# A change to a kernel

A Trainium2 kernel in Tile for eight cores. Each change is traced through the code before it is run; then its result is given, and at the end why.

## The inputs

From the reference program:

~~~python
D_MODEL = 2048
BATCH = 1
SEQ = 256
DEPTH = 2
CHUNK = 64
N_MIXERS = 2
D_FF = 4 * D_MODEL
NORM_EPS = 1e-6
HGRN_EXPAND = 128
HGRN_HEADS = D_MODEL // HGRN_EXPAND
HGRN_DF = HGRN_HEADS * HGRN_EXPAND
HGRN_DV = D_MODEL // HGRN_HEADS
GLA_HEADS = 4
GLA_KEY_DIM = D_MODEL // 2
GLA_VALUE_DIM = D_MODEL
GLA_DK = GLA_KEY_DIM // GLA_HEADS
GLA_DV = GLA_VALUE_DIM // GLA_HEADS
GLA_GATE_RANK = 16
GLA_GATE_NORMALIZER = 16.0
N_HGRN_LAYERS = (DEPTH + 1) // 2
N_GLA_LAYERS = DEPTH // 2
kernel_name = "hybrid_hgrn2_gla_sqrelu_sandwich"
_drawn_inputs = setup_float32
def setup_float32(seed: int = 0) -> dict:
    key = jax.random.key(0)
    ks = jax.random.split(key, 20)
    nrm = lambda k, shape, s: jax.random.normal(k, shape, jnp.float32) * s
    gain = lambda k, shape: 1.0 + 0.02 * jax.random.normal(k, shape, jnp.float32)
    hgrn_in = 3 * HGRN_DF + D_MODEL
    gla_in = 2 * GLA_KEY_DIM + 2 * GLA_VALUE_DIM + GLA_GATE_RANK
    return {
        "x": jax.random.normal(ks[0], (BATCH, SEQ, D_MODEL), jnp.float32),
        "norm_mix_pre": gain(ks[1], (DEPTH, D_MODEL)),
        "norm_mix_post": gain(ks[2], (DEPTH, D_MODEL)),
        "norm_mlp_pre": gain(ks[3], (DEPTH, D_MODEL)),
        "norm_mlp_post": gain(ks[4], (DEPTH, D_MODEL)),
        "hgrn_w_in": nrm(ks[5], (N_HGRN_LAYERS, D_MODEL, hgrn_in), D_MODEL ** -0.5),
        "hgrn_lb_logits": nrm(ks[6], (DEPTH + 1, HGRN_DF), 0.1),
        "hgrn_norm": gain(ks[7], (N_HGRN_LAYERS, HGRN_DV)),
        "hgrn_w_out": nrm(ks[8], (N_HGRN_LAYERS, D_MODEL, D_MODEL), D_MODEL ** -0.5),
        "gla_w_in": nrm(ks[9], (N_GLA_LAYERS, D_MODEL, gla_in), D_MODEL ** -0.5),
        "gla_w_gk": nrm(ks[10], (N_GLA_LAYERS, GLA_GATE_RANK, GLA_KEY_DIM), GLA_GATE_RANK ** -0.5),
        "gla_b_gk": nrm(ks[11], (N_GLA_LAYERS, GLA_KEY_DIM), 0.1),
        "gla_norm": gain(ks[12], (N_GLA_LAYERS, GLA_DV)),
        "gla_w_out": nrm(ks[13], (N_GLA_LAYERS, D_MODEL, D_MODEL), D_MODEL ** -0.5),
        "mlp_w_up": nrm(ks[14], (DEPTH, D_MODEL, D_FF), D_MODEL ** -0.5),
        "mlp_w_down": nrm(ks[15], (DEPTH, D_FF, D_MODEL), D_FF ** -0.5),
    }
def setup_float32(seed=0):
    import zlib
    import numpy as np
    out = dict(_drawn_inputs(seed))
    spreads = {}
    factors = {'norm_mlp_pre': 2.724,
     'norm_mlp_post': 3.076,
     'hgrn_lb_logits': 6.56,
     'gla_norm': 44.984,
     'norm_mix_post': 2.803,
     'hgrn_norm': 2.83,
     'gla_b_gk': 3.546}
    for name, (base, spread) in spreads.items():
        noise = np.random.default_rng([zlib.crc32(name.encode()), seed]).standard_normal(out[name].shape)
        drawn = base * np.exp(spread * noise) if base else spread * noise
        out[name] = __import__('jax').numpy.asarray(drawn.astype(out[name].dtype))
    for name, factor in factors.items():
        out[name] = (out[name] * factor).astype(out[name].dtype)
    return out
def setup_inputs():
    return {k: jnp.asarray(v).astype(jnp.bfloat16) for k, v in setup_float32(0).items()}
~~~

## The kernel

This version passes the check below.

~~~python
import math
import numpy as np
import ml_dtypes
import concourse.bass as bass
import concourse.tile as tile
from concourse.masks import make_identity
from concourse import mybir
ALL = ("core_a", "core_b", "hbm")
F32 = mybir.dt.float32
BF16 = mybir.dt.bfloat16
A = mybir.AluOpType
ACT = mybir.ActivationFunctionType
ET = mybir.EngineType
D = 2048
KT = 16
KP = 17
EPS = 1e-6
GROUPS = [list(range(8))]
LEVELS = [1, 2, 4, 8, 16, 32, 64]
CLIP = -40.0
def input_shard_spec():
    return {
        "hgrn_lb_logits": (None, ALL),
        "hgrn_w_out": (None, ALL, None),
        "gla_w_gk": (None, None, ("core_a", "core_b")),
        "gla_b_gk": (None, ("core_a", "core_b")),
        "gla_norm": (None, "hbm"),
        "gla_w_out": (None, ALL, None),
        "mlp_w_up": (None, None, ALL),
        "mlp_w_down": (None, ALL, None),
    }
def _masks():
    t = np.arange(128)
    m = np.zeros((128, 7, 64), np.float32)
    for li, s in enumerate(LEVELS):
        odd = t[(t // s) % 2 == 1]
        for c, i in enumerate(odd):
            j = t[(t // (2 * s) == i // (2 * s)) & ((t // s) % 2 == 0)]
            m[j, li, c] = 1.0
    return m.reshape(128, 448).astype(ml_dtypes.bfloat16)
class K:
    pass
def kernel(tc, ins, outs):
    nc = tc.nc
    out = outs[0]
    pid_sp = nc.sync.partition_id()
    pid_pool = nc.gpsimd.partition_id()
    nc.scalar.preload_act_table_set("natural_log_exp_and_others")
    import contextlib
    es = contextlib.ExitStack()
    with es:
        P = es.enter_context(tc.sbuf_pool(name="persist", bufs=1))
        W = es.enter_context(tc.tile_pool(name="wts", bufs=1))
        T = es.enter_context(tc.tile_pool(name="tmp", bufs=2))
        PS = es.enter_context(tc.psum_pool(name="psum", bufs=1))
        es.enter_context(tc.manual_schedule(engines={ET.PE, ET.SP}))
        def mm_bank(name="mm"):
            return PS.tile([128, 512], F32, name=name, tag="mm", bufs=4)
        def att_bank(name="att"):
            return PS.tile([128, 512], F32, name=name, tag="att", bufs=3)
        def st_bank(name="st"):
            return PS.tile([128, 512], F32, name=name, tag="st", bufs=1)
        def order(inst, dep):
            info = mybir.DependencyInfo(mybir.DependencyClass.NoSync, mybir.DependencyReason.DATA)
            tc.add_manual_dep(inst.ins, dep.ins.name, info, reason="order")
        zero = P.tile([128, 512], BF16, name="zero")
        nc.vector.memset(zero[:], 0.0)
        def warm(n):
            wb = att_bank("warm")
            for _ in range(n):
                nc.tensor.matmul(wb[:], lhsT=zero[:, 0:128], rhs=zero[:], start=True, stop=True, skip_group_check=True)
        warm(14)
        x = ins["x"]
        xin = []
        def load_x(hf):
            t = W.tile([128, D], BF16, name=f"xin{hf}", tag=f"dn_{hf}")
            nc.sync.dma_start(out=t[:], in_=x[0, hf * 128:(hf + 1) * 128, :])
            xin.append(t)
        load_x(0)
        identb = P.tile([128, 128], BF16, name="identb")
        make_identity(nc, identb[:])
        nw = P.tile([128, 128], BF16, name="nw")
        misc = P.tile([128, 128], BF16, name="misc")
        nc.vector.memset(misc[:], 0.0)
        keys = ("norm_mix_pre", "norm_mix_post", "norm_mlp_pre", "norm_mlp_post")
        def load_norm(eng, n):
            eng.dma_start(out=nw[n * 32:(n + 1) * 32, :], in_=ins[keys[n]][:, :].rearrange("l (k p) -> (l k) p", p=128))
        load_norm(nc.sync, 0)
        nc.gpsimd.dma_start(out=misc[0:6, :], in_=ins["hgrn_lb_logits"][:, :].rearrange("l (h p) -> (l h) p", p=128))
        nc.gpsimd.dma_start(out=misc[6:7, :], in_=ins["hgrn_norm"][:, :])
        nc.gpsimd.dma_start(out=misc[7:9, :], in_=ins["gla_norm"][:, :].rearrange("o (h p) -> (o h) p", p=128))
        nc.gpsimd.dma_start(out=misc[9:11, :], in_=ins["gla_b_gk"][:, :].rearrange("o (h p) -> (o h) p", p=128))
        for n in range(1, 4):
            load_norm(nc.gpsimd, n)
        masks_d = nc.inline_tensor(_masks(), name="lvl_masks")
        masks = P.tile([128, 448], BF16, name="masks")
        nc.gpsimd.dma_start(out=masks[:], in_=masks_d[:])
        wgk = P.tile([128, 256], BF16, name="wgk")
        nc.vector.memset(wgk[:], 0.0)
        nc.gpsimd.dma_start(out=wgk[0:16, :], in_=ins["gla_w_gk"][0, :, :])
        ident = P.tile([128, 128], F32, name="ident")
        nc.gpsimd.tensor_copy(ident[:], identb[:])
        ones = P.tile([128, 128], F32, name="ones")
        nc.vector.memset(ones[:], 1.0)
        onesb = P.tile([128, 128], BF16, name="onesb")
        nc.vector.memset(onesb[:], 1.0)
        epst = P.tile([128, 1], F32, name="epst")
        nc.vector.memset(epst[:], EPS)
        c40 = P.tile([128, 1], F32, name="c40")
        nc.vector.memset(c40[:], -CLIP)
        def col_w(wt, base_cols, npieces, name, slot, ncols=256, off=None, L=None):
            ap = wt[0, :, :].rearrange("(k p) f -> p k f", p=128)
            t = W.tile([128, KT, ncols], BF16, name=name, tag=slot)
            step = KT // npieces
            for i in range(npieces):
                src = ap[:, i * step:(i + 1) * step, off if off is not None else bass.ds(base_cols, ncols)]
                if L is None:
                    nc.sync.dma_start(out=t[:, i * step:(i + 1) * step, :], in_=src)
                else:
                    L.add(t[:, i * step:(i + 1) * step, :], src)
            return t
        def after(insts, dep):
            if dep is None:
                return
            info = mybir.DependencyInfo(mybir.DependencyClass.Sync, mybir.DependencyReason.DATA)
            for i in insts:
                tc.add_manual_dep(i.ins, dep.ins.name, info, reason="dma turn")
        wi = ins["hgrn_w_in"]
        w1 = {}
        for key, base in (("f", 2048), ("q", 0), ("v", 4096), ("g", 6144)):
            w1[key] = col_w(wi, pid_sp * 256 + base, 4 if key == "f" else 2, f"w1{key}", f"in_{key}")
            if key == "f":
                load_x(1)
        class Loads:
            def __init__(self):
                self.q = []
            def add(self, dst, src):
                self.q.append((dst, src))
            def go(self, n, dep=None):
                for dst, src in self.q[:n]:
                    after([nc.sync.dma_start(out=dst, in_=src)], dep)
                self.q = self.q[n:]
        def load_out(L, wt, name):
            t = W.tile([128, 2, D], BF16, name=name, tag="wout")
            L.add(t[:], wt[0, :, :].rearrange("(k p) f -> p k f", p=128))
            return t
        def load_up(L, l):
            tiles = []
            ap = ins["mlp_w_up"][l, :, :].rearrange("(k p) f -> p k f", p=128)
            for j in range(4):
                t = W.tile([128, 4, 1024], BF16, name=f"up{l}_{j}", tag=f"up_{j}")
                for h in range(2):
                    L.add(t[:, 2 * h:2 * h + 2, :], ap[:, j * 4 + 2 * h:j * 4 + 2 * h + 2, :])
                tiles.append(t)
            return tiles
        def load_down(L, l):
            tiles = []
            ap = ins["mlp_w_down"][l, :, :].rearrange("(k p) f -> p k f", p=128)
            for j in range(4):
                t = W.tile([128, 8, 512], BF16, name=f"dn{l}_{j}", tag=f"dn_{j}")
                for h in range(2):
                    L.add(t[:, 4 * h:4 * h + 4, :], ap[:, 4 * h:4 * h + 4, j * 512:(j + 1) * 512])
                tiles.append(t)
            return tiles
        WN = P.tile([128, 128], F32, name="WN")
        MS = P.tile([128, 16], F32, name="MS")
        Hs = [P.tile([128, KT, 16], F32, name=f"H{hf}") for hf in range(2)]
        def wn(n, l):
            return WN[:, n * 32 + l * 16:n * 32 + (l + 1) * 16]
        ptm = PS.tile([128, 1024], BF16, name="ptm", tag="st", bufs=1)
        nc.tensor.transpose(ptm[:, 0:32], nw[0:32, :], identb[0:32, 0:32])
        WA = P.tile([128, 32], F32, name="WA")
        with tc.high_priority():
            wa_copy = nc.vector.tensor_copy(WA[:], ptm[:, 0:32])
        def late_consts():
            pt = PS.tile([128, 1024], BF16, name="ptc", tag="st", bufs=1)
            nc.tensor.transpose(pt[:, 128:256], misc[:], identb[:])
            nc.vector.tensor_copy(MS[:], pt[:, 128:144])
            lg = MS[:, 0:6].rearrange("p (l h) -> p h l", h=2)
            nc.vector.tensor_reduce(mx[:], lg, axis=mybir.AxisListType.X, op=A.max)
            nc.vector.tensor_tensor(le[:], lg, mx[:].unsqueeze(2).broadcast_to([128, 2, 3]), op=A.subtract)
            nc.scalar.activation(le[:], le[:], ACT.Exp)
            nc.vector.tensor_reduce(lsum[:], le[:], axis=mybir.AxisListType.X, op=A.add)
            nc.vector.reciprocal(lsum[:], lsum[:])
            nc.vector.tensor_tensor(lb[:], le[:, :, 0], lsum[:], op=A.mult)
            nc.vector.tensor_scalar(oml[:], lb[:], -1.0, 1.0, op0=A.mult, op1=A.add)
        def late_weights():
            pt = PS.tile([128, 1024], BF16, name="ptw", tag="st", bufs=1)
            nc.tensor.transpose(pt[:, 0:128], nw[:], identb[:])
            nc.vector.tensor_copy(WN[:], pt[:, 0:128])
            for l in range(2):
                nc.gpsimd.tensor_tensor(WW[:, l * 16:(l + 1) * 16], wn(1, l), wn(2, l), op=A.mult)
        WW = P.tile([128, 32], F32, name="WW")
        lb = P.tile([128, 2], F32, name="lb")
        oml = P.tile([128, 2], F32, name="oml")
        mx = P.tile([128, 2], F32, name="mx")
        le = P.tile([128, 2, 3], F32, name="le")
        lsum = P.tile([128, 2], F32, name="lsum")
        def power(o, i, scale, p):
            l = T.tile([128, 256], F32, name="rsl", tag="rsl")
            n = 1
            for d in i.shape[1:]:
                n *= d
            lv = l[:, 0:n]
            if len(i.shape) == 3:
                lv = lv.rearrange("p (a b) -> p a b", b=i.shape[2])
            nc.scalar.activation(lv, i, ACT.Ln, bias=epst[:], scale=scale)
            return nc.scalar.activation(o, lv, ACT.Exp, scale=p)
        def rsqrt(o, i, scale):
            return power(o, i, scale, -0.5)
        hn0 = []
        def x_norm(hf):
            xt = xin[hf]
            ss = T.tile([128, 2], F32, name=f"xss{hf}")
            jk = W.tile([128, 2048], F32, name=f"xjunk{hf}", tag=["dn_2", "up_2"][hf])
            junk, junk2 = jk[:, 0:1024], jk[:, 1024:2048]
            i1 = nc.scalar.activation(junk, xt[:, 0:1024], ACT.Square, accum_out=ss[:, 0:1])
            if hf == 0:
                nc.vector.scalar_tensor_tensor(junk2, xt[:, 1024:2048], 1.0, xt[:, 1024:2048], op0=A.mult, op1=A.mult, accum_out=ss[:, 1:2])
            else:
                i2 = nc.scalar.activation(junk2, xt[:, 1024:2048], ACT.Square, accum_out=ss[:, 1:2])
                order(i1, ini.ea)
                order(i2, ini.ea)
            s1 = T.tile([128, 1], F32, name=f"xs1{hf}")
            i3 = nc.vector.tensor_tensor(s1[:], ss[:, 0:1], ss[:, 1:2], op=A.add)
            if hf == 1:
                order(i3, ini.ev)
            rs = T.tile([128, 1], F32, name=f"xrs{hf}")
            rsqrt(rs[:], s1[:], 1.0 / D)
            dg = T.tile([128, 128], BF16, name="xdiag", tag="xdiag")
            nc.vector.tensor_scalar(dg[:], identb[:], rs[:], None, op0=A.mult)
            return dg
        def x_flip(hf, dg):
            hn = P.tile([128, KP, 128], BF16, name=f"hn0_{hf}")
            for g in range(4):
                pb = mm_bank("ptx")
                for k in range(4):
                    kt = g * 4 + k
                    nc.tensor.matmul(pb[:, k * 128:(k + 1) * 128], lhsT=xin[hf][:, kt * 128:(kt + 1) * 128], rhs=dg[:], start=True, stop=True, skip_group_check=True)
                if g != 1:
                    ini.ev = nc.vector.tensor_tensor(hn[:, g * 4:g * 4 + 4, :], pb[:].rearrange("p (k t) -> p k t", t=128), WA[:, g * 4:g * 4 + 4].unsqueeze(2).broadcast_to([128, 4, 128]), op=A.mult)
                else:
                    for k in range(4):
                        kt = g * 4 + k
                        ini.ea = nc.scalar.activation(hn[:, kt, :], pb[:, k * 128:(k + 1) * 128], ACT.Copy, scale=WA[:, kt:kt + 1])
            hn0.append(hn)
        ini = K()
        xs0 = x_norm(0)
        x_flip(0, xs0)
        warm(3)
        sel = P.tile([128, 16], BF16, name="sel")
        nc.gpsimd.tensor_copy(sel[:], identb[:, bass.ds(pid_pool * 16, 16)])
        def own_rows():
            pxo = st_bank("pxo")
            for hf in range(2):
                for kt in range(KT):
                    c = hf * 256 + kt * 16
                    nc.tensor.matmul(pxo[:, c:c + 16], lhsT=xin[hf][:, kt * 128:(kt + 1) * 128], rhs=sel[:], start=True, stop=True, skip_group_check=True)
            for hf in range(2):
                nc.scalar.activation(Hs[hf][:], pxo[:, hf * 256:(hf + 1) * 256].rearrange("p (k t) -> p k t", t=16), ACT.Copy)
        HN = [P.tile([128, 8, KP, 16], BF16, name=f"HN{hf}") for hf in range(2)]
        RECV = [P.tile([128, 8, KP, 16], BF16, name=f"RECV{hf}") for hf in range(2)]
        def all_to_all(hf, send, n=KT):
            dst, src = RECV[hf][:, :, 0:n, :], send[:, :, 0:n, :]
            with tc.collective(replica_groups=GROUPS, shared_outs=[RECV[hf][:]], sems=1, stream=f"a2a{hf}") as cc:
                inc = cc.remote_dma_broadcast_einops(
                    dst.rearrange("p r k t -> p r (k t)"), src.rearrange("p r k t -> p r (k t)"),
                    remote_sem=cc.sems[0], rearrange="R p S f -> S p R f")
                cc.wait_inc(cc.sems[0], inc, acquire=[RECV[hf][:]])
        def all_gather(hf, mine, n=KT):
            with tc.collective(replica_groups=GROUPS, shared_outs=[HN[hf][:]], sems=1, stream=f"ag{hf}") as cc:
                inc = cc.remote_dma_broadcast_einops(
                    HN[hf][:, :, 0:n, :].rearrange("p r k t -> p r (k t)"), mine[:, 0:n, :].rearrange("p k t -> p (k t)"),
                    remote_sem=cc.sems[0], repeat="R p f -> S p R f")
                cc.wait_inc(cc.sems[0], inc, acquire=[HN[hf][:]])
        def proj_T(wt, rhs, c0, ncols, name, pb=None, p0=0):
            pb = pb or mm_bank(name)
            nm = ncols // 128
            for m in range(nm):
                for k in range(KT):
                    nc.tensor.matmul(pb[:, p0 + m * 128:p0 + (m + 1) * 128], lhsT=wt[:, k, c0 + m * 128:c0 + (m + 1) * 128], rhs=rhs(k),
                                     start=(k == 0), stop=(k == KT - 1), skip_group_check=True)
            return pb
        def proj_tok(wt, rhs, ncols, name, pb=None, c0=0):
            pb = pb or mm_bank(name)
            for k in range(KT):
                nc.tensor.matmul(pb[:, c0:c0 + ncols], lhsT=rhs(k), rhs=wt[:, k, 0:ncols], start=(k == 0), stop=(k == KT - 1), skip_group_check=True)
            return pb
        KQL = [P.tile([128, 7, 2, 128], BF16, name=f"KQL{hf}") for hf in range(2)]
        def sig_from(x):
            r = T.tile([128, 256], F32, name="xc", tag="xc", bufs=3)
            nc.scalar.activation(r[:], x, ACT.Relu, bias=c40[:])
            e = T.tile([128, 256], F32, name="se", tag="se")
            nc.scalar.activation(e[:], r[:], ACT.Exp, scale=-1.0, bias=c40[:])
            nc.scalar.activation(e[:], e[:], ACT.Ln, bias=1.0)
            s = T.tile([128, 256], F32, name="sg", tag="sg", bufs=2)
            nc.scalar.activation(s[:], e[:], ACT.Exp, scale=-1.0)
            return r, s
        def blk(ap, s, which):
            return ap.rearrange("p h (n e s) -> p h n e s", e=2, s=s)[:, :, :, which, :]
        def new_kq(a):
            a.KQ = T.tile([128, 2, 2, 128], F32, name="kq", tag="kq")
            a.SP = T.tile([128, 2, 2, 128], F32, name="sp", tag="sp")
            nc.gpsimd.memset(a.SP[:, :, 0, :], 1.0)
        def pat(ap, off, dims):
            return bass.AP(ap.tensor, ap.offset + off, [list(ap.ap[0])] + dims)
        def decay_levels(hf, at):
            kq, sp = at.KQ[:], at.SP[:]
            at.KL = KQL[hf]
            at.KQb = T.tile([128, 2, 2, 128], BF16, name="kqb", tag="kqb")
            nc.scalar.activation(at.KQb[:], kq, ACT.Copy)
            first = None
            for li, s in enumerate(LEVELS):
                nb = 64 // s
                for h in range(2):
                    two = [[128 + s, 2], [2 * s, nb], [1, s]]
                    i = nc.vector.tensor_tensor(pat(at.KL[:, li], 128 * h, [[s, 2], [2 * s, nb], [1, s]]), pat(kq, 256 * h, two), pat(sp, 256 * h, two), op=A.mult)
                    if first is None:
                        first = i
                for h in range(2):
                    two = [[128 + s, 2], [2 * s, nb], [1, s]]
                    tot = [[-s, 2], [2 * s, nb], [0, s]]
                    nc.vector.tensor_tensor(pat(sp, 256 * h, two), pat(sp, 256 * h, two), pat(sp, 256 * h + 128 + 2 * s - 1, tot), op=A.mult)
            at.X = T.tile([128, 2, 128], BF16, name="xlev", tag=f"xlev{hf}", bufs=1)
            at.xi = nc.vector.tensor_tensor(at.X[:], at.KQ[:, :, hf, :], at.SP[:, :, hf, :], op=A.mult)
            return first
        def scores(hf, at, prev, nu):
            at.MG, at.MD, at.MX = [], [], []
            gd = att_bank("gd")
            for u in range(nu):
                g = att_bank("g")
                dts = [u] if nu == 2 else [0, 1]
                for li in range(7):
                    for n, d in enumerate(dts):
                        s = LEVELS[li]
                        kl = at.KL[:, li, d, :] if li else at.KQb[:, d, 0, :]
                        nc.tensor.matmul(g[:, li * 64:(li + 1) * 64], lhsT=kl, rhs=at.KL[:, li, d, :].rearrange("p (n e s) -> p n e s", e=2, s=s)[:, :, 1, :],
                                         start=(n == 0), stop=(n == len(dts) - 1), skip_group_check=True)
                for n, d in enumerate(dts):
                    nc.tensor.matmul(gd[:, u * 128:(u + 1) * 128], lhsT=at.KQb[:, d, 0, :], rhs=at.KQb[:, d, 1, :],
                                     start=(n == 0), stop=(n == len(dts) - 1), skip_group_check=True)
                if hf == 1:
                    for n, d in enumerate(dts):
                        nc.tensor.matmul(gd[:, 256 + u * 128:256 + (u + 1) * 128], lhsT=prev.X[:, d, :], rhs=at.X[:, d, :],
                                         start=(n == 0), stop=(n == len(dts) - 1), skip_group_check=True)
                mg = T.tile([128, 448], BF16, name="mg", tag="mg")
                nc.vector.tensor_tensor(mg[:], g[:, 0:448], masks[:], op=A.mult)
                at.MG.append(mg)
            md = T.tile([128, nu, 128], BF16, name="md", tag="md")
            nc.vector.tensor_tensor(md[:], gd[:, 0:nu * 128].rearrange("p (u t) -> p u t", u=nu),
                                    ident[:].unsqueeze(1).broadcast_to([128, nu, 128]), op=A.mult)
            at.MD = md
            if hf == 1:
                mxx = T.tile([128, nu, 128], BF16, name="mxx", tag="mxx")
                nc.scalar.activation(mxx[:], gd[:, 256:256 + nu * 128].rearrange("p (u t) -> p u t", u=nu), ACT.Copy)
                at.MX = mxx
        def attn_out(hf, at, prev, nu):
            ob = mm_bank("oT")
            for e in range(2):
                u = e if nu == 2 else 0
                o = ob[:, e * 128:(e + 1) * 128]
                vs = at.v[:, e * 128:(e + 1) * 128]
                nc.tensor.matmul(o, lhsT=vs, rhs=at.MD[:, u, :], start=True, stop=False, skip_group_check=True)
                for li, s in enumerate(LEVELS):
                    oo = o.rearrange("p (n e s) -> p n e s", e=2, s=s)[:, :, 1, :]
                    last = hf == 0 and li == 6
                    nc.tensor.matmul(oo, lhsT=vs, rhs=at.MG[u][:, li * 64:(li + 1) * 64].rearrange("p (n s) -> p n s", s=s), start=False, stop=last, skip_group_check=True)
                if hf == 1:
                    nc.tensor.matmul(o, lhsT=prev.v[:, e * 128:(e + 1) * 128], rhs=at.MX[:, u, :], start=False, stop=True, skip_group_check=True)
            return ob
        def evac_v(pb, scale=1.0):
            v = T.tile([128, 256], BF16, name="v", tag="v", bufs=2)
            nc.scalar.activation(v[:], pb[:, 0:256], ACT.Copy, scale=scale)
            return v
        def gate(pb, rsb=None):
            x = pb[:, 0:256]
            if rsb is not None:
                xg = T.tile([128, 2, 128], F32, name="xg", tag="xg")
                nc.vector.tensor_tensor(xg[:], x.rearrange("p (e t) -> p e t", t=128), rsb.unsqueeze(1).broadcast_to([128, 2, 128]), op=A.mult)
                x = xg[:].rearrange("p e t -> p (e t)")
            r, s = sig_from(x)
            gs = T.tile([128, 2, 128], F32, name="gs", tag="gs")
            nc.vector.scalar_tensor_tensor(gs[:].rearrange("p e t -> p (e t)"), r[:], -CLIP, s[:], op0=A.subtract, op1=A.mult)
            return gs
        def send_tile(hf):
            return T.tile([128, 8, KP, 16], BF16, name="send", tag=f"send{hf}", bufs=1)
        def evac_send(send, pb, b, act=False):
            dst = send[:, :, b * 4:b * 4 + 4, :].rearrange("p s m t -> p m s t")
            src = pb[:].rearrange("p (m s t) -> p m s t", m=4, t=16)
            if b % 2 == 0 and not act:
                return nc.vector.tensor_copy(dst, src)
            return nc.scalar.activation(dst, src, ACT.Copy)
        def out_proj(send, wt, on, act=False):
            for b in range(4):
                pb = mm_bank("po")
                for m in range(4):
                    for k in range(2):
                        mt = b * 4 + m
                        nc.tensor.matmul(pb[:, m * 128:(m + 1) * 128], lhsT=wt[:, k, mt * 128:(mt + 1) * 128], rhs=on[:, k, :],
                                         start=(k == 0), stop=(k == 1), skip_group_check=True)
                last = evac_send(send, pb, b, act)
            return last
        def col_sums(m):
            sq = T.tile([128, KT, 16], F32, name="sq", tag="sq", bufs=1)
            nc.scalar.activation(sq[:], m, ACT.Square)
            part = T.tile([128, 16], F32, name="part", tag="part")
            nc.vector.tensor_reduce(part[:], sq[:].rearrange("p k t -> p t k"), axis=mybir.AxisListType.X, op=A.add)
            return part
        def all_sums(part):
            sb = st_bank("sb")
            nc.tensor.matmul(sb[:, 0:16], lhsT=ones[:], rhs=part[:], start=True, stop=True)
            return sb[:, 0:16]
        def bt(ap):
            return ap.unsqueeze(1).broadcast_to([128, KT, 16])
        def bk(ap):
            return ap.unsqueeze(2).broadcast_to([128, KT, 16])
        def mtile(hf):
            return T.tile([128, KT, 16], F32, name="m", tag=f"m{hf}", bufs=1)
        def wtile(hf, nm):
            return T.tile([128, KT, 16], F32, name=nm, tag="wk", bufs=3)
        def t16(nm):
            return T.tile([128, 16], F32, name=nm, tag=f"t16{nm}")
        def reduce_dve(hf):
            m = mtile(hf)
            nc.vector.tensor_reduce(m[:], RECV[hf][:, :, 0:KT, :].rearrange("p r k t -> p k t r"), axis=mybir.AxisListType.X, op=A.add)
            return m[:]
        def reduce_pe(hf):
            pm = mm_bank("pm")
            for r in range(8):
                nc.tensor.matmul(pm[:, 0:256], lhsT=identb[:], rhs=RECV[hf][:, r, 0:KT, :].rearrange("p k t -> p (k t)"),
                                 start=(r == 0), stop=(r == 7), skip_group_check=True)
            return pm[:, 0:256].rearrange("p (k t) -> p k t", t=16)
        def reduce_gla(hf):
            ps = [att_bank("pa"), att_bank("pa")]
            sb = st_bank("sh")
            nc.tensor.matmul(sb[:, 0:128], lhsT=onesb[:], rhs=RECV[hf][:, :, KT, :], start=True, stop=True)
            for h in range(4):
                for r in range(2):
                    nc.tensor.matmul(ps[h // 2][:, (h % 2) * 256:(h % 2 + 1) * 256], lhsT=identb[:],
                                     rhs=RECV[hf][:, 2 * h + r, 0:KT, :].rearrange("p k t -> p (k t)"),
                                     start=(r == 0), stop=(r == 1), skip_group_check=True)
            hs = T.tile([128, 4, 16], F32, name="hs", tag="hs")
            nc.vector.tensor_reduce(hs[:], sb[:, 0:128].rearrange("p (h r t) -> p h t r", r=2, t=16), axis=mybir.AxisListType.X, op=A.add)
            rsh = T.tile([128, 4, 16], F32, name="rsh", tag="rsh")
            rsqrt(rsh[:], hs[:], 1.0 / 512)
            mh = T.tile([128, 4, KT, 16], BF16, name="mh", tag="mh", bufs=1)
            for i in range(2):
                nc.vector.tensor_tensor(mh[:, 2 * i:2 * i + 2, :, :], ps[i][:].rearrange("p (h k t) -> p h k t", h=2, t=16),
                                        rsh[:, 2 * i:2 * i + 2, :].unsqueeze(2).broadcast_to([128, 2, KT, 16]), op=A.mult)
            yield
            pm = mm_bank("pm")
            for h in range(4):
                nc.tensor.matmul(pm[:, 0:256], lhsT=identb[:], rhs=mh[:, h].rearrange("p k t -> p (k t)"), start=(h == 0), stop=(h == 3), skip_group_check=True)
            return pm[:, 0:256].rearrange("p (k t) -> p k t", t=16)
        rs2 = [None, None]
        hwi = [None, None]
        def chain_mix(hf, l, red):
            if red is reduce_gla:
                g = reduce_gla(hf)
                with tc.high_priority():
                    next(g)
                yield
            with tc.high_priority():
                if red is reduce_gla:
                    try:
                        next(g)
                    except StopIteration as e:
                        m = e.value
                else:
                    m = red(hf)
                hwa = wtile(hf, "hwa")
                nc.gpsimd.tensor_tensor(hwa[:], Hs[hf][:], bk(wn(2, l)), op=A.mult)
                part = col_sums(m)
                mww = wtile(hf, "mww")
                nc.vector.tensor_tensor(mww[:], m, bk(WW[:, l * 16:(l + 1) * 16]), op=A.mult)
            yield
            with tc.high_priority():
                sb = all_sums(part)
                rs = t16("rs")
                rsqrt(rs[:], sb, 1.0 / D)
                nc.vector.tensor_tensor(mww[:], mww[:], bt(rs[:]), op=A.mult)
                hw = T.tile([128, KP, 16], BF16, name="hw", tag=f"hw{hf}", bufs=1)
                hwi[hf] = nc.vector.tensor_tensor(hw[:, 0:KT, :], mww[:], hwa[:], op=A.add)
                all_gather(hf, hw)
            mw = wtile(hf, "mw")
            order(nc.vector.tensor_tensor(mw[:], m, bk(wn(1, l)), op=A.mult), hwi[hf])
            nc.vector.tensor_tensor(mw[:], mw[:], bt(rs[:]), op=A.mult)
            nc.vector.tensor_tensor(Hs[hf][:], Hs[hf][:], mw[:], op=A.add)
            part = col_sums(Hs[hf][:])
            yield
            sb = all_sums(part)
            lv = t16("lv")
            nc.scalar.activation(lv[:], sb, ACT.Ln, bias=epst[:], scale=1.0 / D)
            c1, c2 = T.tile([128, 16], F32, name="c1", tag=f"c1{hf}", bufs=1), T.tile([128, 16], F32, name="c2", tag=f"c2{hf}", bufs=1)
            nc.scalar.activation(c1[:], lv[:], ACT.Exp, scale=-1.0)
            nc.scalar.activation(c2[:], lv[:], ACT.Exp, scale=-2.0)
            rs2[hf] = (c1, c2)
            yield
        def chain_mlp(hf, l, red, tail):
            c1, c2 = rs2[hf]
            with tc.high_priority():
                m = red(hf)
                part = col_sums(m)
                mw = wtile(hf, "mw")
                nc.vector.tensor_tensor(mw[:], m, bk(wn(3, l)), op=A.mult)
                mc = wtile(hf, "mc")
                nc.gpsimd.tensor_tensor(mc[:], mw[:], bt(c1[:]), op=A.mult)
            yield
            with tc.high_priority():
                sb = all_sums(part)
                var = t16("var")
                nc.vector.tensor_tensor(var[:], sb, c2[:], op=A.mult)
                rs = t16("rs")
                rsqrt(rs[:], var[:], 1.0 / D)
                nc.vector.tensor_tensor(mc[:], mc[:], bt(rs[:]), op=A.mult)
                t = tail(hf, mc)
            if t is not None:
                yield from t
            yield
        def tail_mix(hf, mc):
            nc.vector.tensor_tensor(Hs[hf][:], Hs[hf][:], mc[:], op=A.add)
            hw = T.tile([128, KP, 16], BF16, name="hw", tag=f"hw{hf}", bufs=1)
            nc.vector.tensor_tensor(hw[:, 0:KT, :], Hs[hf][:], bk(wn(0, 1)), op=A.mult)
            sq = T.tile([128, KT, 16], F32, name="sq", tag="sq", bufs=1)
            nc.scalar.activation(sq[:], Hs[hf][:], ACT.Square)
            with nc.allow_low_precision("partial sums"):
                hwi[hf] = nc.vector.tensor_reduce(hw[:, KT, :], sq[:].rearrange("p k t -> p t k"), axis=mybir.AxisListType.X, op=A.add)
            all_gather(hf, hw, KP)
        def mlp_up(hf, up, hooks={}):
            u = T.tile([128, 8, 128], BF16, name="u", tag=f"u{hf}", bufs=1)
            for b in range(2):
                pb = mm_bank("pu")
                for m in range(4):
                    mt = b * 4 + m
                    for k in range(KT):
                        nc.tensor.matmul(pb[:, m * 128:(m + 1) * 128], lhsT=up[k // 4][:, k % 4, mt * 128:(mt + 1) * 128], rhs=HN[hf][:, :, k, :],
                                         start=(k == 0), stop=(k == KT - 1), skip_group_check=True)
                    if mt in hooks:
                        next(hooks[mt])
                for c in range(2):
                    cs = slice(c * 256, (c + 1) * 256)
                    uo = u[:, b * 4 + 2 * c:b * 4 + 2 * c + 2, :].rearrange("p m t -> p (m t)")
                    r = T.tile([128, 256], F32, name="r", tag=f"r{c}", bufs=1)
                    if c == 0:
                        nc.scalar.activation(r[:], pb[:, cs], ACT.Relu)
                        nc.scalar.activation(uo, r[:], ACT.Square)
                    else:
                        with tc.high_priority():
                            nc.vector.tensor_scalar(r[:], pb[:, cs], 0.0, None, op0=A.max)
                            nc.vector.tensor_tensor(uo, r[:], r[:], op=A.mult)
            return u
        def mlp_down(hf, dn, u, hooks={}):
            send = send_tile(hf)
            for b in range(4):
                pb = mm_bank("pd")
                for m, k in ([(m, k) for k in range(8) for m in range(4)] if b == 0 else [(m, k) for m in range(4) for k in range(8)]):
                    nc.tensor.matmul(pb[:, m * 128:(m + 1) * 128], lhsT=dn[b][:, k, m * 128:(m + 1) * 128], rhs=u[:, k, :],
                                     start=(k == 0 and (b > 0 or m == 0)), stop=(k == 7), skip_group_check=True)
                last = evac_send(send, pb, b, True)
                if b in hooks:
                    next(hooks[b])
            all_to_all(hf, send)
            return last
        def rhs0(hf):
            return lambda k: hn0[hf][:, k, :]
        def rhsn(hf):
            return lambda k: HN[hf][:, :, k, :]
        HC = hn0
        def rhsc(hf):
            return lambda k: HC[hf][:, k, :]
        at = [K(), K()]
        hg_gain = [MS[:, 6:7], MS[:, 6:7]]
        def proj2(wt, hf, name):
            pb = mm_bank(name)
            ks = [0, 1, 2, 3, 8, 9, 10, 11, 12, 13, 14, 15, 4, 5, 6, 7]
            for k in ks:
                for m in range(2):
                    nc.tensor.matmul(pb[:, m * 128:(m + 1) * 128], lhsT=wt[:, k, m * 128:(m + 1) * 128], rhs=rhs0(hf)(k),
                                     start=(k == 0 and m == 0), stop=(k == ks[-1]), skip_group_check=True)
            return pb
        def hg_f(hf, pf=None):
            new_kq(at[hf])
            pf = pf or proj2(w1["f"], hf, "pf")
            _, s = sig_from(pf[:, 0:256])
            f, k = at[hf].SP[:, :, 1, :], at[hf].KQ[:, :, 0, :]
            for h in range(2):
                nc.vector.tensor_scalar(f[:, h, :], s[:, h * 128:(h + 1) * 128], oml[:, h:h + 1], lb[:, h:h + 1], op0=A.mult, op1=A.add)
            nc.vector.tensor_scalar(k, f, -1.0, 1.0, op0=A.mult, op1=A.add)
        def hg_q(hf):
            r, s = sig_from(proj2(w1["q"], hf, "pq")[:, 0:256])
            nc.vector.scalar_tensor_tensor(at[hf].KQ[:, :, 1, :], r[:].rearrange("p (h t) -> p h t", t=128), -CLIP, s[:].rearrange("p (h t) -> p h t", t=128), op0=A.subtract, op1=A.mult)
            first = decay_levels(hf, at[hf])
            if hf == 1:
                order(first, at[0].xi)
        def hg_v(hf):
            at[hf].v = evac_v(proj_tok(w1["v"], rhs0(hf), 256, "pv"))
        def hg_g(hf, pg=None):
            pg = pg or proj_T(w1["g"], rhs0(hf), 0, 128, "pg")
            at[hf].gs = gate(proj_T(w1["g"], rhs0(hf), 128, 128, "pg", pg, 128))
        def hg_out_a(hf):
            a = at[hf]
            a.ob = attn_out(hf, a, at[0], 2)
            a.osq = T.tile([128, 256], BF16, name="osq", tag="osq")
            nc.scalar.activation(a.osq[:], a.ob[:, 0:256], ACT.Square)
            a.t = T.tile([128, 256], F32, name="ot", tag="ot", bufs=1)
            nc.vector.scalar_tensor_tensor(a.t[:], a.ob[:, 0:256], MS[:, 6:7], a.gs[:].rearrange("p h t -> p (h t)"), op0=A.mult, op1=A.mult)
        def hg_out_b(hf):
            a = at[hf]
            sb = mm_bank("osum")
            nc.tensor.matmul(sb[:, 0:256], lhsT=onesb[:], rhs=a.osq[:], start=True, stop=True)
            rs = T.tile([128, 256], F32, name="ors", tag="ors", bufs=1)
            rsqrt(rs[:], sb[:, 0:256], 1.0 / 128)
            a.on = T.tile([128, 2, 128], BF16, name="on", tag="on")
            nc.vector.tensor_tensor(a.on[:].rearrange("p h t -> p (h t)"), a.t[:], rs[:], op=A.mult)
        def hg_out_c(hf):
            send = send_tile(hf)
            last = out_proj(send, wout1, at[hf].on, hf == 0)
            all_to_all(hf, send)
            return last
        with tc.high_priority():
            pf = proj2(w1["f"], 0, "pf")
            late_consts()
            hg_f(0, pf)
        x_flip(1, x_norm(1))
        L0 = Loads()
        wout1 = load_out(L0, ins["hgrn_w_out"], "wout1")
        up1 = load_up(L0, 0)
        L0.go(7)
        dn1 = load_down(L0, 0)
        with tc.high_priority():
            hg_q(0)
        hg_f(1)
        late_weights()
        own_rows()
        hg_q(1)
        with tc.high_priority():
            hg_v(0); hg_g(0)
            scores(0, at[0], at[0], 2)
        hg_v(1)
        with tc.high_priority():
            hg_out_a(0)
        pg = proj_T(w1["g"], rhs0(1), 0, 128, "pg")
        with tc.high_priority():
            hg_out_b(0)
        hg_g(1, pg)
        with tc.high_priority():
            last = hg_out_c(0)
        L0.go(3, last)
        cA = chain_mix(0, 0, reduce_pe)
        scores(1, at[1], at[0], 2)
        warm(2)
        next(cA)
        hg_out_a(1)
        next(cA)
        hg_out_b(1)
        warm(2)
        L0.go(3, hg_out_c(1))
        cB = chain_mix(1, 0, reduce_dve)
        wg = ins["gla_w_in"]
        w2 = {}
        L1 = Loads()
        w2["r"] = col_w(wg, None, 1, "w2r", "in_r", ncols=16, off=slice(6144, 6160), L=L1)
        for key, base, mul, slot in (("k", 1024, None, "in_f"), ("q", 0, None, "in_q"), ("v", 2048, 256, "in_v"), ("g", 4096, 256, "in_g")):
            off = (pid_sp // 2) * 256 + base if mul is None else pid_sp * 256 + base
            w2[key] = col_w(wg, off, 2, f"w2{key}", slot, L=L1)
        w2r = w2["r"]
        wout2 = load_out(L1, ins["gla_w_out"], "wout2")
        u = [None, None]
        u[0] = mlp_up(0, up1, {0: cA, 1: cB, 5: cB})
        L0.go(4, hwi[1])
        L1.go(3, hwi[1])
        L1.go(4, mlp_down(0, dn1, u[0], {1: cB}))
        cA = chain_mlp(0, 0, reduce_dve, tail_mix)
        u[1] = mlp_up(1, up1, {0: cA, 5: cA})
        L1.go(3, hwi[0])
        L2 = Loads()
        up2 = load_up(L2, 1)
        gl_gain = [MS[:, 7:8], MS[:, 8:9]]
        at = [K(), K()]
        def gl_k(hf, hook=None):
            a = at[hf]
            new_kq(a)
            sb = st_bank("sx")
            nc.tensor.matmul(sb[:, 0:128], lhsT=onesb[:], rhs=HN[hf][:, :, KT, :], start=True, stop=True, skip_group_check=True)
            a.rsx = T.tile([128, 129], F32, name="rsx", tag="rsx")
            a.rsb, a.rsc = a.rsx[:, 0:128], a.rsx[:, 128:129]
            rsqrt(a.rsb, sb[:, 0:128], 1.0 / D)
            pr = att_bank("pr")
            for k in range(KT):
                nc.tensor.matmul(pr[0:16, 0:128], lhsT=w2r[:, k, :], rhs=HN[hf][:, :, k, :], start=(k == 0), stop=(k == KT - 1), skip_group_check=True)
            rT = T.tile([16, 128], BF16, name="rT", tag="rT")
            nc.vector.tensor_tensor(rT[:], pr[0:16, 0:128], a.rsb[0:16, :], op=A.mult)
            pk = proj_T(w2["k"], rhsn(hf), 0, 256, "pk")
            if hook is not None:
                next(hook)
            pg = att_bank("pgk")
            for d in range(2):
                nc.tensor.matmul(pg[:, d * 128:(d + 1) * 128], lhsT=wgk[0:16, d * 128:(d + 1) * 128], rhs=rT[:], start=True, stop=True, skip_group_check=True)
            xg = T.tile([128, 2, 128], F32, name="xg", tag="xg")
            ab = T.tile([128, 2, 128], F32, name="ab", tag="se")
            for d in range(2):
                nc.scalar.activation(ab[:, d, :], pg[:, d * 128:(d + 1) * 128], ACT.Abs, bias=MS[:, 9 + d:10 + d])
                nc.vector.tensor_scalar(xg[:, d, :], pg[:, d * 128:(d + 1) * 128], MS[:, 9 + d:10 + d], 0.0, op0=A.add, op1=A.min)
            nc.scalar.activation(ab[:], ab[:], ACT.Exp, scale=-1.0)
            nc.scalar.activation(ab[:], ab[:], ACT.Ln, bias=1.0)
            nc.vector.tensor_tensor(xg[:], xg[:], ab[:], op=A.subtract)
            a.fi = nc.scalar.activation(a.SP[:, :, 1, :], xg[:], ACT.Exp, scale=1.0 / 16)
            nc.vector.tensor_tensor(a.KQ[:, :, 0, :], pk[:, 0:256].rearrange("p (h t) -> p h t", t=128), a.rsb.unsqueeze(1).broadcast_to([128, 2, 128]), op=A.mult)
        def gl_q(hf):
            a = at[hf]
            pq = proj_T(w2["q"], rhsn(hf), 0, 256, "pq")
            nc.vector.scalar_tensor_tensor(a.KQ[:, :, 1, :], pq[:, 0:256].rearrange("p (h t) -> p h t", t=128), 1.0 / 16, a.rsb.unsqueeze(1).broadcast_to([128, 2, 128]), op0=A.mult, op1=A.mult)
            decay_levels(hf, a)
        def gl_h(hf):
            for k0, k1 in ((16, 17), (0, 4), (4, 8), (8, 12), (12, 16)):
                nc.scalar.activation(HC[hf][:, k0:k1, :].rearrange("p k (r t) -> p k r t", t=16), HN[hf][:, :, k0:k1, :].rearrange("p r k t -> p k r t"), ACT.Copy)
        def gl_c(hf):
            a = at[hf]
            sb = st_bank("sy")
            nc.tensor.matmul(sb[:, 128:129], lhsT=HC[hf][:, KT, :], rhs=onesb[:, 0:1], start=True, stop=True, skip_group_check=True)
            rsqrt(a.rsc, sb[:, 128:129], 1.0 / D)
        def gl_v(hf):
            at[hf].v = evac_v(proj_tok(w2["v"], rhsc(hf), 256, "pv"), at[hf].rsc)
        def gl_g(hf, pg=None):
            pg = pg or proj_T(w2["g"], rhsn(hf), 0, 128, "pg")
            at[hf].gs = gate(proj_T(w2["g"], rhsn(hf), 128, 128, "pg", pg, 128), at[hf].rsb)
        def gl_attn(hf):
            a = at[hf]
            a.send = send_tile(hf)
            ob = attn_out(hf, a, at[0], 1)
            a.on = T.tile([128, 2, 128], BF16, name="on", tag="on")
            for e in range(2):
                nc.vector.scalar_tensor_tensor(a.on[:, e, :], ob[:, e * 128:(e + 1) * 128], MS[:, 7 + e:8 + e], a.gs[:, e, :], op0=A.mult, op1=A.mult)
            osq = T.tile([128, 256], F32, name="osq", tag="ot", bufs=1)
            nc.scalar.activation(osq[:], ob[:, 0:256], ACT.Square)
            nc.gpsimd.tensor_tensor(a.send[:, :, KT, :], osq[:, 0:128].rearrange("p (s t) -> p s t", t=16),
                                    osq[:, 128:256].rearrange("p (s t) -> p s t", t=16), op=A.add)
        def gl_out(hf):
            last = out_proj(at[hf].send, wout2, at[hf].on)
            all_to_all(hf, at[hf].send, KP)
            return last
        def early():
            gl_k(0); gl_q(0); gl_h(0)
            yield
        L2.go(4)
        L2.go(4, mlp_down(1, dn1, u[1], {1: early()}))
        dn2 = load_down(L2, 1)
        cB = chain_mlp(1, 0, reduce_pe, tail_mix)
        gl_c(0)
        gl_v(0)
        pg = proj_T(w2["g"], rhsn(0), 0, 128, "pg")
        next(cB)
        gl_g(0, pg)
        next(cB)
        with tc.high_priority():
            scores(0, at[0], at[0], 1)
        with tc.high_priority():
            gl_attn(0)
        warm(6)
        with tc.high_priority():
            last = gl_out(0)
        L2.go(4, last)
        cA = chain_mix(0, 1, reduce_gla)
        gl_k(1, cA)
        gl_q(1)
        next(cA)
        pg = proj_T(w2["g"], rhsn(1), 0, 128, "pg")
        next(cA)
        L2.go(4, hwi[0])
        gl_h(1)
        gl_g(1, pg)
        gl_c(1); gl_v(1)
        cB = chain_mix(1, 1, reduce_gla)
        def late():
            scores(1, at[1], at[0], 1)
            yield
            gl_attn(1)
            yield
            gl_out(1)
            yield
        lt = late()
        u[0] = mlp_up(0, up2, {0: lt, 2: lt, 3: lt, 4: cA, 7: cB})
        mlp_down(0, dn2, u[0], {0: cB, 1: cB})
        ov = out[0, :, :].flatten().rearrange("(x q p) -> q x p", q=128, p=256)
        def tail_out(hf, mc):
            hT = T.tile([128, 2, 16, 8], BF16, name="hT", tag="hT", bufs=1)
            with tc.high_priority():
                nc.vector.tensor_tensor(hT[:].rearrange("p g t j -> p t j g"), Hs[hf][:].rearrange("p (j g) t -> p t j g", g=2), mc[:].rearrange("p (j g) t -> p t j g", g=2), op=A.add)
            yield
            pf = PS.tile([128, 256], BF16, name="pfin", tag="att", bufs=3)
            for g in range(2):
                nc.tensor.transpose(pf[:, g * 128:(g + 1) * 128], hT[:, g].rearrange("p t j -> p (t j)"), identb[:])
            fin = T.tile([128, 2, 128], BF16, name="fin", tag="fin", bufs=1)
            nc.vector.tensor_copy(fin[:].rearrange("p g q -> p (g q)"), pf[:])
            with tc.collective(replica_groups=GROUPS, shared_outs=[OUTB[hf][:]], sems=1, stream=f"fin{hf}") as cc:
                inc = cc.remote_dma_broadcast_einops(OUTB[hf][:], fin[:].rearrange("p g q -> p (g q)"), remote_sem=cc.sems[0], repeat="R p f -> S p R f")
                cc.wait_inc(cc.sems[0], inc, acquire=[OUTB[hf][:]])
            nc.sync.dma_start(out=ov[:, hf * 8:(hf + 1) * 8, :], in_=OUTB[hf][:])
        OUTB = [W.tile([128, 8, 256], BF16, name=f"outb{hf}", tag=f"in_{'fq'[hf]}") for hf in range(2)]
        cA = chain_mlp(0, 1, reduce_dve, tail_out)
        u[1] = mlp_up(1, up2, {0: cB, 1: cA, 5: cA, 7: cA})
        mlp_down(1, dn2, u[1])
        warm(10)
        cB = chain_mlp(1, 1, reduce_pe, tail_out)
        next(cB); next(cB); next(cB)
~~~

## The check

Each version is built for the chip and then run in the instruction-level simulator with its race detector on. The run must end, and the outputs must be finite and agree with the reference within bounds. A version can fail by a data race, a semaphore race, a deadlock, NaN or inf, wrong values, a read of memory that it has not written, or a refusal by the build. The simulator fills memory that was never written with NaN and refuses most reads of bytes that still belong to an earlier tile. Tile gives a tile its slot at its first write; tiles of one tag take their slots in the order in which the code first writes them, while other ready work may be reordered; a deadlock over slots is found when the kernel is built.

## Change 1, to the kernel above

~~~diff
--- before.py
+++ after.py
@@ -129,7 +129,7 @@
         w1 = {}
         for key, base in (("f", 2048), ("q", 0), ("v", 4096), ("g", 6144)):
             w1[key] = col_w(wi, pid_sp * 256 + base, 4 if key == "f" else 2, f"w1{key}", f"in_{key}")
-            if key == "f":
+            if key == "q":
                 load_x(1)
         class Loads:
             def __init__(self):
@@ -148,9 +148,9 @@
             tiles = []
             ap = ins["mlp_w_up"][l, :, :].rearrange("(k p) f -> p k f", p=128)
             for j in range(4):
-                t = W.tile([128, 4, 1024], BF16, name=f"up{l}_{j}", tag=f"up_{j}")
+                t = W.tile([128, KT, 256], BF16, name=f"up{l}_{j}", tag=f"up_{j}")
                 for h in range(2):
-                    L.add(t[:, 2 * h:2 * h + 2, :], ap[:, j * 4 + 2 * h:j * 4 + 2 * h + 2, :])
+                    L.add(t[:, 8 * h:8 * h + 8, :], ap[:, 8 * h:8 * h + 8, j * 256:(j + 1) * 256])
                 tiles.append(t)
             return tiles
         def load_down(L, l):
@@ -212,19 +212,15 @@
         def x_norm(hf):
             xt = xin[hf]
             ss = T.tile([128, 2], F32, name=f"xss{hf}")
-            jk = W.tile([128, 2048], F32, name=f"xjunk{hf}", tag=["dn_2", "up_2"][hf])
+            jk = W.tile([128, 2048], F32, name=f"xjunk{hf}", tag=f"dn_{2 + hf}")
             junk, junk2 = jk[:, 0:1024], jk[:, 1024:2048]
-            i1 = nc.scalar.activation(junk, xt[:, 0:1024], ACT.Square, accum_out=ss[:, 0:1])
             if hf == 0:
-                nc.vector.scalar_tensor_tensor(junk2, xt[:, 1024:2048], 1.0, xt[:, 1024:2048], op0=A.mult, op1=A.mult, accum_out=ss[:, 1:2])
+                nc.scalar.activation(junk, xt[:, 0:1024], ACT.Square, accum_out=ss[:, 0:1])
             else:
-                i2 = nc.scalar.activation(junk2, xt[:, 1024:2048], ACT.Square, accum_out=ss[:, 1:2])
-                order(i1, ini.ea)
-                order(i2, ini.ea)
+                nc.vector.scalar_tensor_tensor(junk, xt[:, 0:1024], 1.0, xt[:, 0:1024], op0=A.mult, op1=A.mult, accum_out=ss[:, 0:1])
+            nc.vector.scalar_tensor_tensor(junk2, xt[:, 1024:2048], 1.0, xt[:, 1024:2048], op0=A.mult, op1=A.mult, accum_out=ss[:, 1:2])
             s1 = T.tile([128, 1], F32, name=f"xs1{hf}")
-            i3 = nc.vector.tensor_tensor(s1[:], ss[:, 0:1], ss[:, 1:2], op=A.add)
-            if hf == 1:
-                order(i3, ini.ev)
+            nc.vector.tensor_tensor(s1[:], ss[:, 0:1], ss[:, 1:2], op=A.add)
             rs = T.tile([128, 1], F32, name=f"xrs{hf}")
             rsqrt(rs[:], s1[:], 1.0 / D)
             dg = T.tile([128, 128], BF16, name="xdiag", tag="xdiag")
@@ -238,13 +234,12 @@
                     kt = g * 4 + k
                     nc.tensor.matmul(pb[:, k * 128:(k + 1) * 128], lhsT=xin[hf][:, kt * 128:(kt + 1) * 128], rhs=dg[:], start=True, stop=True, skip_group_check=True)
                 if g != 1:
-                    ini.ev = nc.vector.tensor_tensor(hn[:, g * 4:g * 4 + 4, :], pb[:].rearrange("p (k t) -> p k t", t=128), WA[:, g * 4:g * 4 + 4].unsqueeze(2).broadcast_to([128, 4, 128]), op=A.mult)
+                    nc.vector.tensor_tensor(hn[:, g * 4:g * 4 + 4, :], pb[:].rearrange("p (k t) -> p k t", t=128), WA[:, g * 4:g * 4 + 4].unsqueeze(2).broadcast_to([128, 4, 128]), op=A.mult)
                 else:
                     for k in range(4):
                         kt = g * 4 + k
-                        ini.ea = nc.scalar.activation(hn[:, kt, :], pb[:, k * 128:(k + 1) * 128], ACT.Copy, scale=WA[:, kt:kt + 1])
+                        nc.scalar.activation(hn[:, kt, :], pb[:, k * 128:(k + 1) * 128], ACT.Copy, scale=WA[:, kt:kt + 1])
             hn0.append(hn)
-        ini = K()
         xs0 = x_norm(0)
         x_flip(0, xs0)
         warm(3)
@@ -533,7 +528,7 @@
                 for m in range(4):
                     mt = b * 4 + m
                     for k in range(KT):
-                        nc.tensor.matmul(pb[:, m * 128:(m + 1) * 128], lhsT=up[k // 4][:, k % 4, mt * 128:(mt + 1) * 128], rhs=HN[hf][:, :, k, :],
+                        nc.tensor.matmul(pb[:, m * 128:(m + 1) * 128], lhsT=up[mt // 2][:, k, (mt % 2) * 128:(mt % 2 + 1) * 128], rhs=HN[hf][:, :, k, :],
                                          start=(k == 0), stop=(k == KT - 1), skip_group_check=True)
                     if mt in hooks:
                         next(hooks[mt])
@@ -621,21 +616,22 @@
             pf = proj2(w1["f"], 0, "pf")
             late_consts()
             hg_f(0, pf)
-        x_flip(1, x_norm(1))
         L0 = Loads()
         wout1 = load_out(L0, ins["hgrn_w_out"], "wout1")
         up1 = load_up(L0, 0)
-        L0.go(7)
+        L0.go(6)
         dn1 = load_down(L0, 0)
         with tc.high_priority():
             hg_q(0)
+        warm(5)
+        hg_v(0)
+        x_flip(1, x_norm(1))
         hg_f(1)
+        hg_q(1)
         late_weights()
-        own_rows()
-        hg_q(1)
-        with tc.high_priority():
-            hg_v(0); hg_g(0)
+        with tc.high_priority():
             scores(0, at[0], at[0], 2)
+            hg_g(0)
         hg_v(1)
         with tc.high_priority():
             hg_out_a(0)
@@ -643,15 +639,17 @@
         with tc.high_priority():
             hg_out_b(0)
         hg_g(1, pg)
+        own_rows()
         with tc.high_priority():
             last = hg_out_c(0)
-        L0.go(3, last)
+        L0.go(2, last)
         cA = chain_mix(0, 0, reduce_pe)
         scores(1, at[1], at[0], 2)
         warm(2)
         next(cA)
         hg_out_a(1)
         next(cA)
+        L0.go(1, hwi[0])
         hg_out_b(1)
         warm(2)
         L0.go(3, hg_out_c(1))
@@ -667,7 +665,7 @@
         wout2 = load_out(L1, ins["gla_w_out"], "wout2")
         u = [None, None]
         u[0] = mlp_up(0, up1, {0: cA, 1: cB, 5: cB})
-        L0.go(4, hwi[1])
+        L0.go(5, hwi[1])
         L1.go(3, hwi[1])
         L1.go(4, mlp_down(0, dn1, u[0], {1: cB}))
         cA = chain_mlp(0, 0, reduce_dve, tail_mix)
~~~

### Trace

**Step 1, the hunks.**
- w1 loop: `load_x(1)` moves from after the f loads to after the q loads (tag `dn_1`).
- `load_up`: tiles become `[128, KT, 256]`, tags `up_0`..`up_3`, cut by columns instead of by k.
- `x_norm`: `xjunk1` moves from tag `up_2` to `dn_3`; for hf=1 both square sums run on VectorE; the `order` calls go.
- `x_flip`: the `ini.ev`/`ini.ea` assignments and `ini = K()` go.
- `mlp_up`: `lhsT` index follows the new tiles.
- Main sequence: `L0.go(6)`; `warm(5)`, `hg_v(0)`, `x_flip(1, x_norm(1))` after `hg_q(0)`; `hg_q(1)` before `late_weights`; `hg_g(0)` after `scores(0)`; `own_rows` after `hg_g(1, pg)`.
- Load turns: `L0.go(2, last)`, `L0.go(1, hwi[0])`, `L0.go(5, hwi[1])`.

**Step 2, weight layout.** `mlp_w_up` is sharded in its last dim over ALL, so a core holds 8192/8 = 1024 columns. `ap` is [128, 16, 1024]. Tile j takes columns j*256..j*256+255; h=0 fills k 0-7, h=1 fills k 8-15, so all 16 k are written. The reader uses `up[mt // 2][:, k, (mt % 2) * 128:...]`. mt=0: tile 0, columns 0-127. mt=3: tile 1, columns 128-255, global 384-511, which is 3*128. mt=7: tile 3, columns 128-255, global 896-1023. Each is the old column block, with K still p within k. Size is 16*256*2 = 8192 bytes, as 4*1024*2 was. The runs are 512 B, and one DMA has 128*8 = 1024 of them, 64 per engine at k=16, far below the 65,535 limit that the Trainium skill gives in "DMA: Bandwidth & Descriptors".

**Step 3, the count of L0.** The queue is wout1 (1), up (8), dn (8) = 17. `L0.go(6)`, called before `load_down`, sends wout1, up 0/0, 0/1, 1/0, 1/1, 2/0. Three remain, then 8 are appended. `go(2, last)`: up 2/1, 3/0. `go(1, hwi[0])`: up 3/1. `go(3, hg_out_c(1))`: dn 0/0, 0/1, 1/0. `go(5, hwi[1])`: dn 1/1, 2/0, 2/1, 3/0, 3/1. The sum is 6+2+1+3+5 = 17, so no half is left unloaded. The last up half is issued before `mlp_up(0, up1, ...)` is traced, and every dn half before `mlp_down(0, ...)`. Thus no matmul reads a tile ahead of its write in the code.

**Step 4, is `hwi[0]` set?** `chain_mix(0, 0, reduce_pe)` yields first after `mww`; its second trip sets `hwi[hf] = nc.vector.tensor_tensor(...)` and traces `all_gather`. `L0.go(1, hwi[0])` stands after the second `next(cA)`, so it is an instruction, not None. `hwi[1]` is set by hook 5 of `mlp_up(0)`, the second `next(cB)`, before `L0.go(5, hwi[1])`.

**Step 5, can the SP queue block itself?** SP is kept in code order. The DMA of up 3/1 waits on `hwi[0]`, which needs `RECV[0]`, PE sums and `Hs[0]`. `all_to_all(0, send)`, `reduce_pe(0)`, `all_sums` and `own_rows` are all traced earlier. Peers likewise need only their own `a2a0`, also earlier. Which queue carries the remote DMA is not printed; even on SP, a2a0 precedes this wait, and a2a1 behind it is not needed for `hwi[0]`. The PE instructions before that sum are `scores(1)` and `warm(2)`, and neither reads an up tile. mt=6, the first reader of tile 3, comes later on PE. No cycle forms.

**Step 6, slots of W.** `dn_0`: xin0, then dn1_0. `dn_1`: xin1, then dn1_1. `dn_2` and `dn_3`: a junk, then dn1_2, dn1_3. With one buffer each, dn1_0 must wait for the last reader of xin0, which is now the late `own_rows`. Its matmuls come before `hg_out_c(0)` on PE, and dn1_0 is first written at `go(3, hg_out_c(1))`, after them in code. The release cannot depend on dn1. For `up_2`, `xjunk1` has gone, so the early `L0.go(6)` touches that tag with no earlier tenant pending; that would have been a tag-order question had the junk stayed there. `xjunk1` in `dn_3` is 2048*4 = 8192 bytes, equal to a dn tile of 8*512*2. SBUF does not grow.

**Step 7, x_norm(1).** `scalar_tensor_tensor` on xin1 with both tensor inputs starting at partition 0 in SBUF and `accum_out=ss[:, 0:1]` has the form hf=0 already uses. Both columns of `ss` are written before the add that reads them; they are one tracked tile, so the wait the Trainium skill demands for a same-engine read after write comes from Tile. The two junk halves are disjoint. The removed `order` calls were `NoSync` edges, and dependences on `xin`, `ss` and `dg` remain tracked. No use of `ini` survives in the printed code.

**Step 8, who fills `hn0[1]`?** `hg_v(0)` uses `rhs0(0)`, appended by `x_flip(0, xs0)`. `hg_f(1)` and `hg_q(1)` follow `x_flip(1, ...)`, which appends index 1. `load_x(1)` fills `xin[1]` in the key loop, traced long before.

**Step 9, PSUM with PE in order.** The mm order is now pf0, pq0, pv0, four ptx, pf1, pq1, pg0, pv1, oT0, pg1, osum, po. Could a fifth first write wait on a reader behind it? pq0 is freed by its Relu into `xc`, pv0 by `evac_v`, ptx by the WA products, pq1 by its Relu. All are inputs of earlier work. oT0 waits for `gs` of half 0, whose pg0 matmuls precede it. The three att banks hold gd and two g in `scores(0)`; `warm(5)` has only its own matmuls to finish. The single st slot goes ptm, ptc, ptw, pxo, then the sums of cA: ptw is read by the WN copy, pxo by two Copy activations, and nothing waits on a later st tile.

**Step 10, T tags.** `xc` (3) and `sg` (2) are still written f0, q0, f1, q1, g0, g1. g0's `sg` needs f1's read, which depends on `x_flip(1)`, earlier on PE. `kq`/`sp` go half 0, half 1; `v` goes v0, v1. `mg` pairs for `scores(1)` wait on `attn_out(0)`, earlier on PE. `decay_levels(1)` is ordered after `at[0].xi`, which `hg_q(0)` has already traced.

**Step 11, moved reads.** `Hs` is first written by `own_rows` and first read by `hwa` in the first `next(cA)`, which comes after. `sel` is written before that. WN and WW come from `late_weights`, before `chain_mix`. In `own_rows` each 16-column output is one start-and-stop matmul, so clearing bank bits loses no partial sum.

**Step 12, second layer.** up2's first four pieces are issued at `L2.go(4)`, after `mlp_up(1, up1, ...)` in code. They now fill tiles 0 and 1, and wait for all readers of up1_0 and up1_1, which are already on PE.

**Step 13, weighing.** No fault followed from any step. The riskiest access is dn1_0 over xin0 now that `own_rows` reads so late; it is closed by `own_rows()` standing before `L0.go(3, hg_out_c(1))`. The forecast is that this version will pass; the remaining doubt lies in the builder's ordering of slots under mixed priorities.

Verdict before the run: it passes the check (chance of passing: 90 in 100).

### Result

The version passed the check.

## Why change 1 passed

A near version deadlocked:

~~~text
concourse.bass_interp.DeadlockException: Deadlock detected!
Tile sp_2007 (needed by I-2008, InstMemset from kernel.py::299) is waiting for a slot of tag 'sp' (without tag= or offset=, a tile's tag is its name) of pool 'tmp' (bufs=2); all of that tag's slots are held by sp_1576, sp_455.
Tile xjunk1_415 (needed by I-416, InstTensorScalarPtr from kernel.py::220) is waiting for a slot of tag 'up_2' of pool 'wts' (bufs=1); all of that tag's slots are held by up0_2_304.
If the tiles on a line above must be live at the same time, raise bufs= for their tag or give some of them another tag.
[cut]
~~~

From that version to this one:

~~~diff
--- before.py
+++ after.py
@@ -213,5 +213,5 @@
             xt = xin[hf]
             ss = T.tile([128, 2], F32, name=f"xss{hf}")
-            jk = W.tile([128, 2048], F32, name=f"xjunk{hf}", tag=["dn_2", "up_2"][hf])
+            jk = W.tile([128, 2048], F32, name=f"xjunk{hf}", tag=f"dn_{2 + hf}")
             junk, junk2 = jk[:, 0:1024], jk[:, 1024:2048]
             if hf == 0:
~~~

`load_up` runs before `x_norm(1)`, and `L0.go(6)` sends wout1, both halves of up tiles 0 and 1, and the first half of tile 2. So up0_2 takes the single `up_2` buffer before `xjunk1` is written. The line that keeps this right is `tag=f"dn_{2 + hf}"`. `xjunk1` gets `dn_3`, whose next tenant, `dn1[3]` (named `dn0_3`), is first written by `L0.go(5, hwi[1])`, long after `x_norm(1)`.

The near version differs only there. Its message says `xjunk1_415` waits for `up_2`, held by `up0_2_304`. That tile is freed only after `mlp_up` reads it, and those matmuls stand behind `x_flip(1, x_norm(1))` on the PE, which `manual_schedule` keeps in code order. `x_flip(1)` needs `dg`, hence the junk-writing instruction: a cycle. The `sp_2007` line is likely a consequence: `sp_455` is likely half 1's tile in `hg_f(1)`, stuck behind the same flip.

The kernel before the change also used `up_2`, but `x_flip(1, x_norm(1))` stood before `L0.go(7)`. The rule comes from the section on the check, and the message agrees with it: a tile takes its slot at first write, in code order per tag.

The trace in hindsight. The forecast was right. Step 6 decided it: it saw that `xjunk1` had left `up_2`, noted that `L0.go(6)` then meets no earlier tenant, and called it a tag-order question had the junk stayed. It did not follow that to the cycle, and step 13 named dn1_0 over xin0 as riskiest instead of this slot.

Step 5 is false: "The PE instructions before that sum are `scores(1)` and `warm(2)`". The matmuls of `hg_out_a(1)` also stand before the second `next(cA)`; they read no up tile either, so its conclusion holds.

The counts of steps 2 and 3 recount correctly (17 loads). The result settles the slot-order doubt of step 13. It does not tell which queue carries the remote DMA, which step 5 left open, only that this queue causes no deadlock in this build. It settles nothing about the chip.

To carry over. When loads are moved ahead of a scratch tile that borrows a weight's single-buffer tag, count which pieces the early call sends and check that none takes that tag before the scratch tile's first write, if that weight's readers stand behind the scratch on an in-order engine.
